# A change to a kernel

A Trainium2 kernel in raw Bass. Each change is traced through the code before it is run; then its result is given, and at the end why.

## The inputs

From the reference program:

~~~python
D_MODEL = 1024
BATCH = 1
SEQ = 1024
DEPTH = 1
CHUNK = 64
Q_BLOCK = 128
HEAD_DIM = 64
A_HEADS = 4
A_VDIM = 2 * HEAD_DIM
B_HEADS = 8
B_LEFT_CHUNKS = 8
B_BAND = (B_LEFT_CHUNKS + 1) * CHUNK
B_REL_CLIP = 128
C_HEADS = 8
T5_BUCKETS = 32
T5_MAX_DIST = 2048
N_BRANCH = 3
A_QK_W = A_HEADS * 2 * HEAD_DIM
A_V_W = A_HEADS * A_VDIM
B_W = B_HEADS * HEAD_DIM
C_W = C_HEADS * HEAD_DIM
IN_WIDTH = 2 * A_QK_W + A_V_W + 3 * B_W + 3 * C_W + C_HEADS + N_BRANCH * D_MODEL
D_FF = -(-8 * D_MODEL // (3 * 256)) * 256
RMS_EPS = 1e-6
NEG_INF = -1e30
kernel_name = "hybrid_gated_diff_band_forget_block"
_drawn_inputs = setup_inputs
def setup_inputs(seed: int = 0) -> dict:
    key = jax.random.key(seed)
    ks = jax.random.split(key, 20)
    f32 = jnp.float32
    nrm = lambda k, shape, s: jax.random.normal(k, shape, f32) * s
    return {
        "x": nrm(ks[0], (BATCH, SEQ, D_MODEL), 1.0),
        "norm_mix_g": 1.0 + nrm(ks[1], (DEPTH, D_MODEL), 0.05),
        "w_in": nrm(ks[2], (DEPTH, D_MODEL, IN_WIDTH), D_MODEL ** -0.5),
        "b_forget": jax.random.uniform(ks[3], (DEPTH, C_HEADS), f32, 2.0, 6.0),
        "diff_lambda": nrm(ks[4], (DEPTH, 4, HEAD_DIM), 0.1),
        "diff_subln_g": 1.0 + nrm(ks[5], (DEPTH, A_VDIM), 0.05),
        "t5_table": nrm(ks[6], (T5_BUCKETS, A_HEADS), 0.5),
        "b_rel_table": nrm(ks[7], (DEPTH, B_REL_CLIP + CHUNK, B_HEADS), 0.5),
        "w_br_a": nrm(ks[8], (DEPTH, A_V_W, D_MODEL), A_V_W ** -0.5),
        "w_br_b": nrm(ks[9], (DEPTH, B_W, D_MODEL), B_W ** -0.5),
        "w_br_c": nrm(ks[10], (DEPTH, C_W, D_MODEL), C_W ** -0.5),
        "w_out": nrm(ks[11], (DEPTH, D_MODEL, D_MODEL), D_MODEL ** -0.5),
        "norm_ffn_g": 1.0 + nrm(ks[12], (DEPTH, D_MODEL), 0.05),
        "w_gate_up": nrm(ks[13], (DEPTH, D_MODEL, 2 * D_FF), D_MODEL ** -0.5),
        "w_down": nrm(ks[14], (DEPTH, D_FF, D_MODEL), D_FF ** -0.5),
        "final_norm_g": 1.0 + nrm(ks[15], (D_MODEL,), 0.05),
    }
def setup_inputs(seed=0):
    import zlib
    import numpy as np
    out = dict(_drawn_inputs(seed))
    spreads = {}
    factors = {'diff_lambda': 50.801}
    for name, (base, spread) in spreads.items():
        noise = np.random.default_rng([zlib.crc32(name.encode()), seed]).standard_normal(out[name].shape)
        drawn = base * np.exp(spread * noise) if base else spread * noise
        out[name] = __import__('jax').numpy.asarray(drawn.astype(out[name].dtype))
    for name, factor in factors.items():
        out[name] = (out[name] * factor).astype(out[name].dtype)
    return out
~~~

## The kernel

This version passes the check below. Parts that the changes do not touch are left out, as marked.

~~~python
import math
from contextlib import ExitStack
import numpy as np
import concourse.bass as bass
from concourse import mybir
F32 = mybir.dt.float32
F32R = mybir.dt.float32r
ALU = mybir.AluOpType
ACT = mybir.ActivationFunctionType
AX = mybir.AxisListType
P = 128
D = 1024
T = 1024
KT = D // P
TT = T // P
HALF = 512
CHUNK = 64
HD = 64
A_HEADS, B_HEADS, C_HEADS = 4, 8, 8
BR_W = 512
BR_COLS = 3 * BR_W
BR_K = BR_W // P
N_BRANCH = 3
# ... lines 24 to 29 left out
D_FF = -(-8 * D // (3 * 256)) * 256
EPS = 1e-6
# ... lines 32 to 34 left out
UPB = UNITS // N_BRANCH
STEPS = 16
GROUPS = 8
BAND_TILES = 5
A_SPAN = T
B_SPAN = BAND_TILES * P
# ... lines 41 to 46 stand in the diff
    return 2 * (s // 4) + s % 2, s % 4 // 2
def tiles_of(branch, i):
    if branch == 1:
        first = max(0, i - BAND_TILES + 1)
        return first, i + 1 - first
# ... lines 52 to 66 left out
GROUP_PIECES = KT // PIECE_K
# ... lines 68 to 91 left out
def build(nc, x, norm_mix_g, w_in, b_forget, diff_lambda, diff_subln_g, t5_table, b_rel_table,
# ... lines 93 to 105 left out
    with ExitStack() as whole:
        sb = lambda name, shape, dt=F32: whole.enter_context(nc.sbuf_tensor(name, shape, dt))
        keep = dict(
# ... lines 109 to 112 left out
            h_hi=sb("h_hi", [P, KT, T], F32R), h_lo=sb("h_lo", [P, KT, T], F32R),
            bias=sb("bias", [P, 2, 2, T]),
            gate_first=sb("gate_first", [P, T]),
            w_raw=sb("w_raw", [P, 2, KT, P]),
            w_hi=sb("w_hi", [P, 2, KT, P], F32R), w_lo=sb("w_lo", [P, 2, KT, P], F32R),
        )
        keep["heads_stored"] = whole.enter_context(nc.semaphore("heads_stored"))
        ps = whole.enter_context(nc.psum_tensor("ps", [P, 8 * HALF], F32))
# ... lines 121 to 123 left out
        with ExitStack() as late:
            merged = late.enter_context(nc.sbuf_tensor("merged", [P, KT * T], F32))
            keep["act_hi"] = late.enter_context(nc.sbuf_tensor("act_hi", [P, BR_K, T], F32R))
            keep["act_lo"] = late.enter_context(nc.sbuf_tensor("act_lo", [P, BR_K, T], F32R))
            block_merge(nc, ps, keep, scratch, merged, w_in_k, (w_br_a, w_br_b, w_br_c), w_out)
            block_ffn(nc, ps, keep, merged, x_tiles, w_out, w_gate_up, w_down, final_norm_g, out)
def bank(ps, n, width=HALF, rows=P):
    return ps[0:rows, n * HALF:n * HALF + width]
def three_passes(nc, out, w_hi, w_lo, x_hi, x_lo, first, last):
    nc.tensor.matmul(out, w_hi, x_hi, start=first, stop=False)
    nc.tensor.matmul(out, w_hi, x_lo, start=False, stop=False)
    return nc.tensor.matmul(out, w_lo, x_hi, start=False, stop=last)
def block_norm(nc, ps, keep, scratch, x_tiles, norm_mix_g, w_in_k, b_forget, diff_lambda, diff_subln_g,
               t5_table, b_rel_table, norm_ffn_g, t5_onehot, rel_onehot):
    h_hi, h_lo = keep["h_hi"], keep["h_lo"]
    with ExitStack() as ctx:
        sb = lambda name, shape, dt=F32: ctx.enter_context(nc.sbuf_tensor(name, shape, dt))
        sem = lambda name: ctx.enter_context(nc.semaphore(name))
        ident = sb("ident", [P, P])
        x_all = sb("x_all", [P, TT, D])
        junk = sb("square_out", [P, 2, D])
        ssq, mean, root, inv, tmp = (sb(n, [P, TT]) for n in ("ssq", "mean", "root", "inv", "newton"))
        rstd = sb("rstd", [P, TT])
# ... lines 147 to 158 left out
        squared, mean_done, root_done, rstd_done = sem("squared"), sem("mean_done"), sem("root_done"), sem("rstd_done")
# ... lines 160 to 207 left out
        def _(act):
# ... lines 209 to 217 left out
            for half in range(2):
                for t in range(4 * half, 4 * half + 4):
# ... lines 220 to 222 left out
                    nc.scalar.activation(junk[:, t % 2, :], x_all[:, t, :], ACT.Square,
                                         accum_out=ssq[:, t:t + 1]).then_inc(squared, 1)
# ... lines 225 to 335 left out
def newton_rstd(nc, link, rstd, mean, root, inv, tmp):
    link(nc.vector.reciprocal(inv, root))
    link(nc.vector.tensor_tensor(tmp, inv, inv, ALU.mult))
    link(nc.vector.tensor_tensor(tmp, tmp, mean, ALU.mult))
    link(nc.vector.tensor_scalar(tmp, tmp, -0.5, 1.5, ALU.mult, ALU.add))
    link(nc.vector.tensor_tensor(rstd, inv, tmp, ALU.mult))
def block_attention(nc, ps, keep, scratch, w_in_k, w_br_b):
    h_hi, h_lo, ident = keep["h_hi"], keep["h_lo"], keep["ident_r"][:, :].bitcast(F32)
    with ExitStack() as ctx:
        sb = lambda name, shape, dt=F32: ctx.enter_context(nc.sbuf_tensor(name, shape, dt))
        sem = lambda name: ctx.enter_context(nc.semaphore(name))
# ... lines 347 to 351 left out
        w_raw, w_hi, w_lo = keep["w_raw"], keep["w_hi"], keep["w_lo"]
# ... lines 353 to 359 left out
        o_low = sb("o_low", [P, 2 * P])
# ... lines 361 to 366 left out
        w_hi_done, w_split = sem("w_hi_done"), sem("w_split")
# ... lines 368 to 403 left out
        PART = [1, 0, 2]
# ... lines 405 to 770 left out
        def _(pe):
            def piece(unit, n, slot):
                g, part = divmod(n, GROUP_PIECES)
                j = g // 2
                cols = slice((g % 2) * HALF, (g % 2 + 1) * HALF)
# ... lines 776 to 850 left out
            def times_v_bc(b, c, g):
# ... lines 852 to 857 left out
                for k in both + one:
                    lo = 0 if first + k <= i else P
                    hi = 2 * P if first + k >= tiles_of(b, i + 1)[0] else P
# ... lines 861 to 904 left out
def block_merge(nc, ps, keep, scratch, merged, w_in_k, w_br, w_out):
    h_hi, h_lo, ident = keep["h_hi"], keep["h_lo"], keep["ident_r"][:, :].bitcast(F32)
    with ExitStack() as ctx:
        sb = lambda name, shape, dt=F32: ctx.enter_context(nc.sbuf_tensor(name, shape, dt))
        sem = lambda name: ctx.enter_context(nc.semaphore(name))
        o_flat = keep["bias"].rearrange("p u m t -> p (u m t)")
        o_in = o_flat.rearrange("p (t f) -> p t f", t=TT)
        o_hi = [sb("o_hi", [P, BR_K, T], F32R), keep["act_hi"]]
        o_lo = [sb("o_lo", [P, BR_K, T], F32R), keep["act_lo"]]
        g_raw, g_hi, g_lo = (keep[n][:, 0, :, :] for n in ("w_raw", "w_hi", "w_lo"))
# ... lines 915 to 921 stand in the diff
        b_loaded, b_high, b_split = sem("branch_w_loaded"), sem("branch_w_hi"), sem("branch_w_split")
        squared, ssq_done, mean_done, root_done = sem("sub_squared"), sem("sub_ssq"), sem("sub_mean"), sem("sub_root")
        chain = sem("merge_chain")
        out_loaded, out_high, out_low = sem("w_out_loaded"), sem("w_out_hi"), sem("w_out_lo")
        m_high, m_low = sem("merged_first_hi"), sem("merged_first_lo")
        staged, turned, o_hi_done, o_lo_done = sem("heads_staged"), sem("o_turned"), sem("o_hi_done"), sem("o_lo_done")
        gate_ready, branch_ready = sem("gate_ready"), sem("branch_ready")
        sig_done, gated, summed = sem("sig_done"), sem("gated_done"), sem("merge_summed")
        ORDER = (1, 2, 0)
        TURNS = TT
        LAST = N_BRANCH * KT - 1
        def over_tiles(eng, b, body):
# ... lines 934 to 936 left out
            end = KT - 1 if b == N_BRANCH - 1 else KT
            with eng.Fori(2 if b == 0 else 1, end) as nt:
                body(nt, nt + KT * b)
            if end < KT:
                body(KT - 1, LAST)
        def flat(parts):
            return parts.rearrange("p k t -> p (k t)")
# ... lines 944 to 949 stand in the diff
            def load_c_heads():
                sp.wait_ge(keep["heads_stored"], 16 * (UNITS + 1))
                for u in range(UPB):
                    sp.wait_ge(o_lo_done, 2 * u + 2)
                    sp.dma_start(o_flat[:, u * T:(u + 1) * T], scratch["heads_bc"][1, u]).then_inc(c_loaded, 16)
            def load_a_heads():
                sp.wait_ge(o_lo_done, 2 * TURNS)
                sp.dma_start(o_in, scratch["heads_a"].rearrange("(t p) f -> p t f", p=P)).then_inc(a_loaded, 16)
            sp.dma_start(o_flat[:, EARLY_UNITS * T:].rearrange("p (u t) -> p u t", t=T),
                         scratch["heads_bc"][0, EARLY_UNITS:].rearrange("u p t -> p u t")).then_inc(b_rest_loaded, 16)
            for b in range(N_BRANCH):
                br = w_br[ORDER[b]][0].rearrange("(k p) n -> p k n", p=P)
                def slabs(nt, q):
                    if isinstance(q, int) and q <= 1:
                        sp.sem_inc(g_loaded, 16)
                    else:
                        if not isinstance(q, int):
                            sp.wait_ge(g_split, 1)
                        sp.wait_ge(g_split, q)
                        sp.dma_start(g_raw, w_in_k[:, :, bass.ds(nt * P + (GATE_COL + ORDER[b] * D), P)]).then_inc(g_loaded, 16)
                    if isinstance(q, int) and q == 0:
                        sp.sem_inc(b_loaded, 16)
                    else:
                        if not isinstance(q, int):
                            sp.wait_ge(b_split, 1)
                        sp.wait_ge(b_split, q)
                        sp.dma_start(b_raw, br[:, :, bass.ds(nt * P, P)]).then_inc(b_loaded, 16)
                    if isinstance(q, int) and q == 1:
# ... lines 978 to 987 stand in the diff
                act.wait_ge(g_loaded, 16 * q + 16)
                if not isinstance(q, int) or q:
                    act.wait_ge(gate_ready, 2 * q)
                nc.scalar.activation(g_hi, g_raw, ACT.Copy).then_inc(g_high, 1)
            def part_high(b, t):
                if b == 0 and t == 2 * EARLY_UNITS:
                    act.wait_ge(b_rest_loaded, 16)
                if b == 1 and isinstance(t, int) and t == 0:
                    act.wait_ge(c_loaded, 16 * UPB)
                nc.scalar.activation(flat(o_hi[b])[:, bass.ds(t * HALF, HALF)], o_flat[:, bass.ds(t * HALF, HALF)],
                                     ACT.Copy).then_inc(o_hi_done, 1)
            def o_high(b, t):
                if ORDER[b] != 0:
                    part_high(b, t)
                    return
                act.wait_ge(turned, t + 1)
                nc.scalar.activation(o_hi[b % 2][:, :, bass.ds(t * P, P)], turn_view(t), ACT.Copy,
                                     scale=keep["gain_sub"][:, :]).then_inc(o_hi_done, 1)
            def tile_body(b, nt, q):
                if isinstance(q, int) and q == 0:
# ... lines 1008 to 1044 stand in the diff
            def link(ins):
                chained[0] += 1
                ins.then_inc(chain, 1)
                dve.wait_ge(chain, chained[0])
            def gate_low(q):
                dve.wait_ge(g_high, q + 1)
                nc.vector.tensor_tensor(g_lo, g_raw, g_hi.bitcast(F32), ALU.subtract).then_inc(g_split, 1)
            def o_low(b, t):
                dve.wait_ge(o_hi_done, t + (TURNS * b + 1))
                if ORDER[b] != 0:
                    cols = bass.ds(t * HALF, HALF)
                    nc.vector.tensor_tensor(flat(o_lo[b])[:, cols], o_flat[:, cols], flat(o_hi[b])[:, cols].bitcast(F32),
                                            ALU.subtract).then_inc(o_lo_done, 1)
                    return
                part = o_lo[b % 2][:, :, bass.ds(t * P, P)]
                nc.vector.scalar_tensor_tensor(out=part, in0=turn_view(t), scalar=keep["gain_sub"][:, :],
# ... lines 1061 to 1076 stand in the diff
                newton_rstd(nc, link, rstd[:, :], mean[:, :], root[:, :], inv[:, :], tmp[:, :])
            def stage(t):
                dve.wait_ge(turned, t)
                src = o_in[:, bass.ds(t, 1), :].rearrange("p t f -> p (t f)")
                split = lambda ap: ap.rearrange("p (h f) -> p h f", h=A_HEADS)
                gains = rstd[:, bass.ds(t * A_HEADS, A_HEADS)].rearrange("p (h f) -> p h f", f=1)
                nc.vector.tensor_tensor(split(o_tile[:, :]), split(src), gains.to_broadcast([P, A_HEADS, P]),
                                        ALU.mult).then_inc(staged, 1)
            def tile_body(b, nt, q):
                if isinstance(q, int) and q == 0:
# ... lines 1087 to 1097 stand in the diff
                    split_first()
                elif not (isinstance(q, int) and q == 0):
                    gate_low(q + 1)
                for half in range(2):
                    dst = merged[:, bass.ds(nt * T + half * HALF, HALF)]
                    dve.wait_ge(sig_done, 2 * q + (half + 1))
                    dve.wait_ge(branch_ready, 2 * q + (half + 1))
                    nc.vector.tensor_tensor(prod[:, half, :] if b else dst, bank(ps, 2 + half), sig[:, half, :],
                                            ALU.mult).then_inc(gated, 1)
                    if b:
                        dve.wait_ge(gated, 2 * q + (half + 1))
                        nc.vector.tensor_tensor(dst, dst, prod[:, half, :], ALU.add).then_inc(summed, 1)
                if b == N_BRANCH - 2 and isinstance(nt, int):
                    norm_heads()
                if b == N_BRANCH - 2:
                    stage(nt)
# ... lines 1114 to 1123 stand in the diff
            for b in range(N_BRANCH):
                over_tiles(dve, b, lambda nt, q: tile_body(b, nt, q))
        @block.tensor
        def _(pe):
            def turn(t):
                pe.wait_ge(staged, t + 1)
                pe.wait_ge(o_lo_done, t + 2 * TURNS)
                for k in range(BR_K):
                    last = nc.tensor.transpose(turn_view(t)[:, k, :], o_tile[:, k * P:(k + 1) * P], ident[:, :])
                last.then_inc(turned, 1)
            def gate(q, halves=(0, 1)):
                pe.wait_ge(g_split, q + 1)
                for half in halves:
                    cols = slice(half * HALF, (half + 1) * HALF)
                    for k in range(KT):
                        last = three_passes(nc, bank(ps, half), g_hi[:, k, :], g_lo[:, k, :],
# ... lines 1140 to 1152 stand in the diff
                    turn(nt - 1)
                if isinstance(nt, int) and nt == 0:
                    pe.wait_ge(o_lo_done, TURNS * (b + 1))
                pe.wait_ge(b_split, q + 1)
                for half in range(2):
                    cols = slice(half * HALF, (half + 1) * HALF)
                    for k in range(BR_K):
                        last = three_passes(nc, bank(ps, 2 + half), b_hi[:, k, :], b_lo[:, k, :],
                                            o_hi[b % 2][:, k, cols], o_lo[b % 2][:, k, cols], k == 0, k == BR_K - 1)
# ... lines 1162 to 1167 stand in the diff
    PAIRS = FT // 2
    OUT_GROUPS = KT // 2
    OUTS = TT * 2
    with ExitStack() as ctx:
        sb = lambda name, shape, dt=F32: ctx.enter_context(nc.sbuf_tensor(name, shape, dt))
        sem = lambda name: ctx.enter_context(nc.semaphore(name))
        res = sb("residual", [P, TT, D])
        act_hi, act_lo = keep["act_hi"], keep["act_lo"]
        w_raw, gu_hi, gu_lo = (keep[n].rearrange("p s k n -> p s (k n)") for n in ("w_raw", "w_hi", "w_lo"))
# ... lines 1177 to 1183 stand in the diff
        gain_loaded = sem("gain_loaded")
        w_loaded = [sem("wf_loaded0"), sem("wf_loaded1")]
        w_hi_done, w_split = sem("wf_hi_done"), sem("wf_split4")
        m_hi, m_lo = sem("merged_hi"), sem("merged_lo")
        down_ready, added = sem("down_ready"), sem("res_added")
        squared, mean_done, root_done, scaled, turned, h2_hi, h2_lo = (sem("res_" + n) for n in
            ("squared", "mean_done", "root_done", "scaled", "turned", "h_hi", "h_lo"))
        chain = sem("res_chain")
# ... lines 1192 to 1197 stand in the diff
        out_tiles = out[0].rearrange("(t p) d -> p t d", p=P)
        G0, U0, G1, U1, D0, D1, D0_LAST, D1_LAST = range(8)
        w_hi = {kind: gu_hi[:, kind % 2, :] for kind in (G0, U0, G1, U1, D0_LAST, D1_LAST)} | {D0: down_hi[:, 0, :], D1: down_hi[:, 1, :]}
        w_lo = {kind: gu_lo[:, kind % 2, :] for kind in (G0, U0, G1, U1, D0_LAST, D1_LAST)} | {D0: down_lo[:, 0, :], D1: down_lo[:, 1, :]}
        FIRST = [(G0, 0), (U0, 0), (G1, 0), (U1, 0), (G0, 1)]
        SLABS_OUT = 2 * OUT_GROUPS
        BASE = SLABS_OUT + len(FIRST)
# ... lines 1205 to 1210 stand in the diff
                    for n, (kind, d) in enumerate(order)]
        FIRST_SLABS = [(kind, i, SLABS_OUT + n, (SLABS_OUT + n) % 2, (SLABS_OUT + n) // 2) for n, (kind, i) in enumerate(FIRST)]
        END = BASE + 6 * (PAIRS - 1) - 1
        LAST_SLABS = [(kind, PAIRS - 1, END + n, (END + n) % 2, (END + n) // 2) for n, kind in enumerate((D0_LAST, D1_LAST))]
        def over_pairs(eng, body):
            with eng.Fori(0, (PAIRS - 3) // 2) as it:
# ... lines 1217 to 1222 left out
        def _(sp):
            def load(kind, i, number, slot):
# ... lines 1225 to 1231 left out
                else:
                    col = (0 if kind in (G0, G1) else D_FF) + (P if kind in (G1, U1) else 0)
# ... lines 1234 to 1236 left out
            for number in range(SLABS_OUT):
                if number < 2:
                    sp.sem_inc(w_loaded[number], 16)
                else:
                    sp.wait_ge(w_split, number - 1)
                    sp.dma_start(w_raw[:, number % 2, :], out_w[number]).then_inc(w_loaded[number % 2], 16)
                if number < 4:
                    for t in (2 * number, 2 * number + 1):
                        sp.dma_start(res[:, t, :], x_tiles[:, t, :]).then_inc(res_loaded[t], 16)
                if number == 4:
                    sp.dma_start(gain, final_norm_g.rearrange("(o d) -> o d", o=1).to_broadcast([P, D])).then_inc(gain_loaded, 16)
            for kind, i, number, slot, _ in FIRST_SLABS:
                load(kind, i, number, slot)
            def pair_body(i, par, last):
                for kind, j, number, slot, _ in pair_slabs(i, last):
                    load(kind, j, number, slot)
# ... lines 1253 to 1262 stand in the diff
            elif kind in (D0_LAST, D1_LAST):
                eng.wait_ge(gate_ready if kind == D0_LAST else up_ready, 4 * PAIRS)
            elif kind in (G0, U0):
                if not isinstance(i, int) or i:
                    eng.wait_ge(gate_ready if kind == G0 else up_ready, 4 * i)
            else:
                eng.wait_ge(gate_ready if kind == G1 else up_ready, 4 * i + 2)
        @block.scalar
        def _(act):
            def split_hi(slab):
                kind, i, number, raw, loads = slab
# ... lines 1274 to 1276 left out
            def silu_part(i, j):
                for half in range(2):
# ... lines 1279 to 1282 left out
                    nc.scalar.activation(silu[:, half, :], bank(ps, half), ACT.Silu).then_inc(silu_done, 1)
            def hid_part(i, par, j):
                for half in range(2):
                    act.wait_ge(hid_done, 4 * i + (2 * j + half + 1))
                    nc.scalar.activation(act_hi[:, 2 * par + j, half * HALF:(half + 1) * HALF], hid[:, half, :], ACT.Copy).then_inc(hid_hi, 1)
            def square(t, col):
                if t >= 2:
                    act.wait_ge(squared, col - 1)
                nc.scalar.activation(junk[:, t % 2, :], res[:, t, :], ACT.Square, accum_out=ssq[:, col:col + 1]).then_inc(squared, 1)
            act.sem_inc(w_hi_done, 2)
            act.sem_inc(m_hi, 2)
            for n in range(2, 2 * OUT_GROUPS):
# ... lines 1295 to 1301 stand in the diff
            def take_squares(tiles, norm):
                for t in tiles:
                    act.wait_ge(added, OUTS * (OUT_GROUPS - 1 if norm == 0 else OUT_GROUPS + PAIRS - 1) + 2 * t + 2)
                    if t == 0 and norm == 0:
                        act.wait_ge(m_lo, 2 * OUT_GROUPS)
                    square(t, norm * TT + t)
            def take_root(half, norm):
# ... lines 1309 to 1314 stand in the diff
                    act.wait_ge(turned, g + 1)
                    nc.scalar.activation(h_hi[:, k, half * HALF:(half + 1) * HALF], turn_bank(g), ACT.Copy,
                                         scale=keep["gain_ffn"][:, k:k + 1]).then_inc(h2_hi, 1)
            take_squares(range(0, 4), 0)
            take_root(0, 0)
            take_squares(range(4, 6), 0)
            h_high(0)
            take_squares(range(6, 8), 0)
# ... lines 1323 to 1339 left out
                split_hi(slabs[4])
                silu_part(i, 1)
                if not last:
                    split_hi(slabs[5])
                hid_part(i, par, 1)
# ... lines 1345 to 1353 stand in the diff
            def link(ins):
                chained[0] += 1
                ins.then_inc(chain, 1)
                dve.wait_ge(chain, chained[0])
            def split_lo(slab):
                kind, i, number, raw, _ = slab
                dve.wait_ge(w_hi_done, number + 1)
                nc.vector.tensor_tensor(w_lo[kind], w_raw[:, raw, :], w_hi[kind].bitcast(F32),
                                        ALU.subtract).then_inc(w_split, 1)
            def add_group(group, outputs=range(OUTS)):
                for o in outputs:
                    t, c = divmod(o, 2)
                    cols = slice(c * HALF, (c + 1) * HALF)
                    dve.wait_ge(down_ready, OUTS * group + (o + 1))
                    nc.vector.tensor_tensor(res[:, t, cols], res[:, t, cols], bank(ps, 4 + o % 4), ALU.add).then_inc(added, 1)
            def hid_part(i, par, j):
# ... lines 1370 to 1376 left out
                for half in range(2):
                    cols = slice(half * HALF, (half + 1) * HALF)
# ... lines 1379 to 1382 left out
            def stats(half, norm):
                c = slice(norm * TT + 4 * half, norm * TT + 4 * half + 4)
                dve.wait_ge(squared, norm * TT + 4 * half + 4)
                nc.vector.tensor_scalar(mean[:, c], ssq[:, c], 1.0 / D, EPS, ALU.mult, ALU.add).then_inc(mean_done, 1)
                dve.wait_ge(mean_done, 2 * norm + half + 1)
                dve.wait_ge(root_done, 2 * norm + half + 1)
                newton_rstd(nc, link, rstd[:, c], mean[:, c], root[:, c], inv[:, c], tmp[:, c])
            def h_low(half, ks):
                for k in ks:
                    g = half * KT + k
                    part = (slice(None), k, slice(half * HALF, (half + 1) * HALF))
                    dve.wait_ge(h2_hi, g + 1)
                    nc.vector.scalar_tensor_tensor(out=h_lo[part], in0=turn_bank(g), scalar=keep["gain_ffn"][:, k:k + 1],
                                                   in1=h_hi[part].bitcast(F32), op0=ALU.mult, op1=ALU.subtract).then_inc(h2_lo, 1)
            def scale(half, tiles):
                for t in tiles:
                    if half:
                        dve.wait_ge(turned, KT)
                    nc.vector.tensor_scalar(normed[:, t, :], res[:, 4 * half + t, :], rstd[:, 4 * half + t:4 * half + t + 1],
                                            None, ALU.mult).then_inc(scaled, 1)
            dve.sem_inc(w_split, 2)
# ... lines 1404 to 1410 stand in the diff
                                        ALU.subtract).then_inc(m_lo, 1)
            for group in range(OUT_GROUPS - 1):
                n = 2 * group + 2
                between = {3: (split_out, n), 5: (split_merged, n), 7: (split_out, n + 1), 9: (split_merged, n + 1)}
                for o in range(OUTS):
                    if group == 0 and o % 2 == 0:
                        dve.wait_ge(res_loaded[o // 2], 16)
                    add_group(group, [o])
                    if o in between:
                        split, number = between[o]
                        split(number)
            group = OUT_GROUPS - 1
# ... lines 1423 to 1445 left out
            def pair_body(i, par, last):
# ... lines 1447 to 1451 left out
                if not last:
                    add_group(i + (OUT_GROUPS - 1))
                    split_lo(slabs[5])
                hid_part(i, par, 1)
            over_pairs(dve, pair_body)
            group = OUT_GROUPS + PAIRS - 2
            add_group(group, range(0, 4))
            split_lo(LAST_SLABS[0])
# ... lines 1460 to 1479 stand in the diff
                for o in outputs:
                    t, c = divmod(o, 2)
                    rows, cols = slice(t * P, (t + 1) * P), slice(c * HALF, (c + 1) * HALF)
                    if not isinstance(group, int) or group or o >= 4:
                        pe.wait_ge(added, OUTS * group + (o - 3))
                    for kk in range(2):
                        last = three_passes(nc, bank(ps, 4 + o % 4), a[kk][0][:, rows], a[kk][1][:, rows],
                                            w[kk][0][:, cols], w[kk][1][:, cols], kk == 0, kk == 1)
                    last.then_inc(down_ready, 1)
# ... lines 1489 to 1491 left out
            def up(slab, base_bank, ready, halves=(0, 1)):
                kind, i, number, _, _ = slab
# ... lines 1494 to 1496 left out
                for half in halves:
                    cols = slice(half * HALF, (half + 1) * HALF)
# ... lines 1499 to 1504 left out
            def turn(half, ks):
                pe.wait_ge(scaled, 4 * half + 4)
                for k in ks:
                    g = half * KT + k
                    if k >= 4:
                        pe.wait_ge(h2_lo, g - 3)
                    for j in range(4):
                        last = nc.tensor.transpose(turn_bank(g)[:, j * P:(j + 1) * P], normed[:, j, k * P:(k + 1) * P], ident[:, :])
                    last.then_inc(turned, 1)
            for kp in range(OUT_GROUPS):
# ... lines 1515 to 1522 stand in the diff
            turn(0, range(0, 4))
            down(OUT_GROUPS - 1, a, w, [14])
            turn(0, range(4, KT))
            down(OUT_GROUPS - 1, a, w, [15])
            pe.wait_ge(h2_lo, KT)
            up(FIRST_SLABS[0], 0, gate_ready, [0])
# ... lines 1529 to 1571 left out
    data = {name: inputs[name] for name in _INS} | {"t5_onehot": t5_onehot(), "rel_onehot": rel_onehot()}
# ... lines 1573 to 1580 left out
~~~

## The check

Each version is built for the chip and then run in the instruction-level simulator with its race detector on. The run must end, and the outputs must be finite and agree with the reference within bounds. A version can fail by a data race, a semaphore race, a deadlock, NaN or inf, wrong values, a read of memory that it has not written, or a refusal by the build. The simulator fills memory that was never written with NaN and refuses most reads of bytes that still belong to an earlier tile. The race detector takes semaphore waits and drains, with what follows from them, as order. Queue order serves between TensorE's matmuls and transposes, except in the row-tile case below; on another engine it does not order a compute instruction's write after an earlier compute instruction's read, whatever the distance. It also counts as data races, when nothing orders them, two engines on one PSUM bank and 32-partition quadrant, reads included; two matmuls from different row tiles of one tiling mode into one bank and quadrant; and two Pool instructions in which different Q7 cores both read or both write the same 16 partitions, the cores being counted from each operand's start partition. A wait on an engine's compute instruction covers its earlier compute instructions. Most reads of SBUF or PSUM bytes last written under another tensor's name are refused, padding included.

## Change 1, to the kernel above

~~~diff
--- before.py
+++ after.py
@@ -41,6 +41,7 @@
 A_VEC = A_SPAN + P - 1
 B_VEC = B_SPAN + P - 1
 EARLY_UNITS = 2
+OUTS_EARLY = 4
 def place_of(branch, s):
     if branch == 0:
         return divmod(s, 2)
@@ -915,7 +916,7 @@
         b_raw, b_hi, b_lo = (keep[n][:, 1, 0:BR_K, :] for n in ("w_raw", "w_hi", "w_lo"))
         sig, prod = sb("gate_sigmoid", [P, 2, HALF]), sb("gated", [P, 2, HALF])
         o_tile = sb("heads_tile", [P, BR_W])
-        sq = sb("sub_square", [P, TT * P])
+        sq = sb("sub_square", [P, 2, BR_W])
         ssq, mean, root, inv, tmp, rstd = (sb("sub_" + n, [P, TT * A_HEADS]) for n in ("ssq", "mean", "root", "inv", "tmp", "rstd"))
         b_rest_loaded, c_loaded, a_loaded = sem("b_heads_loaded"), sem("c_heads_loaded"), sem("a_heads_loaded")
         g_loaded, g_high, g_split = sem("gate_w_loaded"), sem("gate_w_hi"), sem("gate_w_split")
@@ -944,6 +945,7 @@
         def turn_view(t):
             return bank(ps, 4 + t % 4 if isinstance(t, int) else 4).rearrange("p (k f) -> p k f", k=BR_K)
         out_w = w_out[0].rearrange("(k p) n -> k p n", p=P)
+        out_raw = [o_flat[:, n * D:(n + 1) * D] for n in range(2)]
         block = ctx.enter_context(nc.Block())
         @block.sync
         def _(sp):
@@ -978,10 +980,11 @@
                         load_c_heads()
                     if isinstance(q, int) and q == KT:
                         load_a_heads()
+                    if isinstance(q, int) and q == 2 * KT:
+                        sp.wait_ge(staged, TURNS)
+                        for n in range(2):
+                            sp.dma_start(out_raw[n], out_w[n]).then_inc(out_loaded, 16)
                 over_tiles(sp, b, slabs)
-            for slot, used in enumerate((g_split, b_split)):
-                sp.wait_ge(used, LAST + 1)
-                sp.dma_start(keep["w_raw"][:, slot, :, :].rearrange("p k n -> p (k n)"), out_w[slot]).then_inc(out_loaded, 16)
         @block.scalar
         def _(act):
             def gate_hi(q):
@@ -1008,37 +1011,42 @@
                     gate_hi(1)
                     for t in range(TURNS):
                         o_high(0, t)
-                if b and isinstance(nt, int) and nt == 0:
+                if b == N_BRANCH - 2 and isinstance(nt, int) and nt == 0:
                     o_high(b, TURNS - 1)
                 if not isinstance(q, int) or q:
                     act.wait_ge(b_loaded, 16 * q + 16)
                     act.wait_ge(branch_ready, 2 * q)
                     nc.scalar.activation(b_hi, b_raw, ACT.Copy).then_inc(b_high, 1)
+                if isinstance(q, int) and q == LAST:
+                    act.wait_ge(summed, 2 * KT + 4)
+                    act.wait_ge(out_loaded, 32)
+                    for k in range(2):
+                        nc.scalar.activation(keep["act_hi"][:, 2 + k, :], merged[:, k * T:(k + 1) * T], ACT.Copy).then_inc(m_high, 1)
+                        nc.scalar.activation(keep["act_hi"][:, k, :], out_raw[k], ACT.Copy).then_inc(out_high, 1)
                 for half in range(2):
                     act.wait_ge(gate_ready, 2 * q + (half + 1))
                     if not isinstance(q, int) or q:
                         act.wait_ge(gated, 2 * q + (half - 1))
                     src = keep["gate_first"][:, half * HALF:(half + 1) * HALF] if isinstance(q, int) and q == 0 else bank(ps, half)
                     nc.scalar.activation(sig[:, half, :], src, ACT.Sigmoid).then_inc(sig_done, 1)
+                    if b == N_BRANCH - 1 and isinstance(nt, int) and nt == 0 and half == 0:
+                        o_high(b, TURNS - 1)
                 if b < N_BRANCH - 1 and not (isinstance(nt, int) and nt == 0):
                     o_high(b + 1, nt - 1)
                 if not (isinstance(q, int) and q in (0, LAST)):
                     gate_hi(q + 1)
                 if b == N_BRANCH - 2 and isinstance(nt, int):
+                    act.wait_ge(a_loaded, 16)
+                    for t in range(TT):
+                        if t >= 2:
+                            act.wait_ge(ssq_done, t - 1)
+                        nc.scalar.activation(sq[:, t % 2, :], o_in[:, t, :], ACT.Square).then_inc(squared, 1)
                     act.wait_ge(mean_done, 1)
                     nc.scalar.activation(root[:, :], mean[:, :], ACT.Sqrt).then_inc(root_done, 1)
             act.sem_inc(g_high, 1)
             act.sem_inc(b_high, 1)
             for b in range(N_BRANCH):
                 over_tiles(act, b, lambda nt, q: tile_body(b, nt, q))
-            for k in range(2):
-                if k == 0:
-                    act.wait_ge(gate_ready, 2 * LAST + 2)
-                    act.wait_ge(summed, 2 * KT + 4)
-                nc.scalar.activation(h_hi[:, k, :], merged[:, k * T:(k + 1) * T], ACT.Copy).then_inc(m_high, 1)
-                act.wait_ge(out_loaded, 32)
-                nc.scalar.activation(keep["act_hi"][:, k, :], keep["w_raw"][:, k, :, :].rearrange("p k n -> p (k n)"),
-                                     ACT.Copy).then_inc(out_high, 1)
         @block.vector
         def _(dve):
             chained = [0]
@@ -1061,16 +1069,11 @@
                                                in1=o_hi[b % 2][:, :, bass.ds(t * P, P)].bitcast(F32),
                                                op0=ALU.mult, op1=ALU.subtract).then_inc(o_lo_done, 1)
             def norm_heads():
-                dve.wait_ge(a_loaded, 16)
-                ssq_v = ssq[:, :].rearrange("p (t h) -> p t h", h=A_HEADS)
-                for h in range(A_HEADS):
-                    part = o_in[:, :, h * P:(h + 1) * P]
-                    if h:
-                        dve.wait_ge(ssq_done, h)
-                    nc.vector.tensor_tensor(sq[:, :].rearrange("p (t f) -> p t f", f=P), part, part, ALU.mult).then_inc(squared, 1)
-                    dve.wait_ge(squared, h + 1)
-                    nc.vector.tensor_reduce(ssq_v[:, :, h], sq[:, :].rearrange("p (t f) -> p t f", f=P), AX.X, ALU.add).then_inc(ssq_done, 1)
-                dve.wait_ge(ssq_done, A_HEADS)
+                for t in range(TT):
+                    dve.wait_ge(squared, t + 1)
+                    nc.vector.tensor_reduce(ssq[:, t * A_HEADS:(t + 1) * A_HEADS], sq[:, t % 2, :].rearrange("p (h f) -> p h f", f=P),
+                                            AX.X, ALU.add).then_inc(ssq_done, 1)
+                dve.wait_ge(ssq_done, TT)
                 nc.vector.tensor_scalar(mean[:, :], ssq[:, :], 1.0 / P, EPS, ALU.mult, ALU.add).then_inc(mean_done, 1)
                 dve.wait_ge(mean_done, 1)
                 dve.wait_ge(root_done, 1)
@@ -1087,11 +1090,13 @@
                     gate_low(1)
                     for t in range(TURNS):
                         o_low(0, t)
-                if b and isinstance(nt, int) and nt == 0:
+                if b == N_BRANCH - 2 and isinstance(nt, int) and nt == 0:
                     o_low(b, TURNS - 1)
                 if not isinstance(q, int) or q:
                     dve.wait_ge(b_high, q + 1)
                     nc.vector.tensor_tensor(b_lo, b_raw, b_hi.bitcast(F32), ALU.subtract).then_inc(b_split, 1)
+                if b == N_BRANCH - 1 and isinstance(nt, int) and nt == 0:
+                    o_low(b, TURNS - 1)
                 if b < N_BRANCH - 1 and not (isinstance(nt, int) and nt == 0):
                     o_low(b + 1, nt - 1)
                 if isinstance(q, int) and q == LAST:
@@ -1114,10 +1119,10 @@
             def split_first():
                 for k in range(2):
                     dve.wait_ge(m_high, k + 1)
-                    nc.vector.tensor_tensor(h_lo[:, k, :], merged[:, k * T:(k + 1) * T], h_hi[:, k, :].bitcast(F32),
-                                            ALU.subtract).then_inc(m_low, 1)
+                    nc.vector.tensor_tensor(keep["act_lo"][:, 2 + k, :], merged[:, k * T:(k + 1) * T],
+                                            keep["act_hi"][:, 2 + k, :].bitcast(F32), ALU.subtract).then_inc(m_low, 1)
                     dve.wait_ge(out_high, k + 1)
-                    nc.vector.tensor_tensor(keep["act_lo"][:, k, :], keep["w_raw"][:, k, :, :].rearrange("p k n -> p (k n)"),
+                    nc.vector.tensor_tensor(keep["act_lo"][:, k, :], out_raw[k],
                                             keep["act_hi"][:, k, :].bitcast(F32), ALU.subtract).then_inc(out_low, 1)
             dve.sem_inc(g_split, 1)
             dve.sem_inc(b_split, 1)
@@ -1140,13 +1145,15 @@
                                             h_hi[:, k, cols], h_lo[:, k, cols], k == 0, k == KT - 1)
                     last.then_inc(gate_ready, 1)
             def tile_body(b, nt, q):
-                if b == N_BRANCH - 1 and isinstance(nt, int) and nt == 0:
-                    turn(TURNS - 1)
                 if isinstance(q, int) and q == 0:
                     pe.sem_inc(gate_ready, 2)
                     gate(1, [0])
                 elif isinstance(q, int) and q == 1:
                     gate(1, [1])
+                elif b == N_BRANCH - 1 and isinstance(nt, int) and nt == 0:
+                    gate(q, [0])
+                    turn(TURNS - 1)
+                    gate(q, [1])
                 else:
                     gate(q)
                 if b == N_BRANCH - 2 and not (isinstance(nt, int) and nt == 0):
@@ -1162,6 +1169,18 @@
                     last.then_inc(branch_ready, 1)
             for b in range(N_BRANCH):
                 over_tiles(pe, b, lambda nt, q: tile_body(b, nt, q))
+            pe.wait_ge(m_low, 2)
+            pe.wait_ge(out_low, 2)
+            for o in range(OUTS_EARLY):
+                first_outputs(nc, ps, keep, o)
+def first_outputs(nc, ps, keep, o):
+    t, c = divmod(o, 2)
+    act_hi, act_lo = keep["act_hi"], keep["act_lo"]
+    rows, cols = slice(t * P, (t + 1) * P), slice(c * HALF, (c + 1) * HALF)
+    for kk in range(2):
+        last = three_passes(nc, bank(ps, 4 + o % 4), act_hi[:, 2 + kk, rows], act_lo[:, 2 + kk, rows],
+                            act_hi[:, kk, cols], act_lo[:, kk, cols], kk == 0, kk == 1)
+    return last
 def block_ffn(nc, ps, keep, merged, x_tiles, w_out, w_gate_up, w_down, final_norm_g, out):
     h_hi, h_lo, ident = keep["h_hi"], keep["h_lo"], keep["ident_r"][:, :].bitcast(F32)
     FT = D_FF // P
@@ -1177,7 +1196,8 @@
         down_hi, down_lo = sb("w_down_hi", [P, 2, D], F32R), sb("w_down_lo", [P, 2, D], F32R)
         silu, hid = (keep["bias"][:, 0, m, :].rearrange("p (h t) -> p h t", h=2) for m in range(2))
         gain = keep["bias"][:, 1, 0, :]
-        ssq, mean, root, inv, tmp, rstd = (sb("res_" + n, [P, 2 * TT]) for n in ("ssq", "mean", "root", "inv", "tmp", "rstd"))
+        mean, root, inv, tmp, rstd = (sb("res_" + n, [P, 2 * TT]) for n in ("mean", "root", "inv", "tmp", "rstd"))
+        ssq = sb("res_ssq", [P, 2 * TT + 1])
         normed = merged[:, 0:4 * D].rearrange("p (t d) -> p t d", t=4)
         junk = merged[:, 4 * D:6 * D].rearrange("p (t d) -> p t d", t=2)
         res_loaded = [sem(f"res_loaded{t}") for t in range(TT)]
@@ -1192,6 +1212,7 @@
         gate_ready, up_ready, silu_done, hid_done, hid_hi, hid_lo = (sem(n) for n in
             ("ffn_gate_ready", "ffn_up_ready", "silu_done", "hid_done", "hid_hi", "hid_lo"))
         final_done, out_stored = sem("final_done"), sem("out_stored")
+        gained, rstd_done, act_final, ssq_joined = sem("gained"), sem("last_rstd"), sem("act_final"), sem("ssq_joined")
         gate_w = w_gate_up[0].rearrange("(k p) n -> p k n", p=P)
         out_w = w_out[0].rearrange("(k p) n -> k p n", p=P)
         down_w = w_down[0].rearrange("(k p) n -> p k n", p=P)
@@ -1205,6 +1226,8 @@
         assert BASE % 2 == 1
         def turn_bank(g):
             return bank(ps, 4 * (g // KT) + g % 4)
+        def out_slab(n):
+            return (h_hi[:, n - 2, :], h_lo[:, n - 2, :]) if n in (2, 3) else (act_hi[:, n % 4, :], act_lo[:, n % 4, :])
         def pair_slabs(i, last=False):
             order = [(U0, 0), (D0, -1), (D1, -1), (G1, 0), (U1, 0)] + ([] if last else [(G0, 1)])
             return [(kind, i + d, 6 * i + (BASE - 6 + n), (BASE + n) % 2, 3 * i + (BASE - 6 + n) // 2)
@@ -1253,10 +1276,16 @@
             over_pairs(sp, pair_body)
             for kind, i, number, slot, _ in LAST_SLABS:
                 load(kind, i, number, slot)
-            for t in range(TT):
+            for t in range(TT - 2):
                 sp.wait_ge(final_done, t + 1)
                 sp.dma_start(out_tiles[:, t, :], res[:, t, :]).then_inc(out_stored, 16)
-            sp.wait_ge(out_stored, 16 * TT)
+            for half in range(2):
+                cols = slice(half * HALF, (half + 1) * HALF)
+                sp.wait_ge(final_done, TT - 1 + half)
+                sp.dma_start(out_tiles[:, TT - 1, cols], res[:, TT - 1, cols]).then_inc(out_stored, 16)
+            sp.wait_ge(act_final, 1)
+            sp.dma_start(out_tiles[:, TT - 2, :], res[:, TT - 2, :]).then_inc(out_stored, 16)
+            sp.wait_ge(out_stored, 16 * (TT + 1))
         def slot_free(eng, kind, i):
             if kind in (D0, D1):
                 eng.wait_ge(down_ready, OUTS * i + OUTS * OUT_GROUPS)
@@ -1295,7 +1324,7 @@
                 act.wait_ge(w_loaded[n % 2], 16 * (n // 2 + 1))
                 if n >= 4:
                     act.wait_ge(down_ready, OUTS * (n // 2 - 1))
-                nc.scalar.activation(act_hi[:, n % 4, :], w_raw[:, n % 2, :], ACT.Copy).then_inc(w_hi_done, 1)
+                nc.scalar.activation(out_slab(n)[0], w_raw[:, n % 2, :], ACT.Copy).then_inc(w_hi_done, 1)
                 nc.scalar.activation(h_hi[:, n, :], merged[:, n * T:(n + 1) * T], ACT.Copy).then_inc(m_hi, 1)
             split_hi(FIRST_SLABS[0])
             split_hi(FIRST_SLABS[1])
@@ -1309,6 +1338,9 @@
                 c = slice(norm * TT + 4 * half, norm * TT + 4 * half + 4)
                 act.wait_ge(mean_done, 2 * norm + half + 1)
                 nc.scalar.activation(root[:, c], mean[:, c], ACT.Sqrt).then_inc(root_done, 1)
+            def take_last_root(number, lo, hi):
+                act.wait_ge(mean_done, number + 1)
+                nc.scalar.activation(root[:, lo:hi], mean[:, lo:hi], ACT.Sqrt).then_inc(root_done, 1)
             def h_high(half):
                 for k in range(KT):
                     g = half * KT + k
@@ -1345,9 +1377,22 @@
             over_pairs(act, pair_body)
             for slab in LAST_SLABS:
                 split_hi(slab)
+            take_squares(range(0, 4), 1)
+            take_root(0, 1)
+            take_squares(range(4, 6), 1)
+            take_last_root(3, TT + 4, TT + 6)
+            take_squares(range(6, 7), 1)
             for half in range(2):
-                take_squares(range(4 * half, 4 * half + 4), 1)
-                take_root(half, 1)
+                col = 2 * TT - 1 + half
+                act.wait_ge(added, OUTS * (OUT_GROUPS + PAIRS - 1) + OUTS - 1 + half)
+                act.wait_ge(squared, col - 1)
+                nc.scalar.activation(junk[:, 1, half * HALF:(half + 1) * HALF], res[:, TT - 1, half * HALF:(half + 1) * HALF], ACT.Square,
+                                     accum_out=ssq[:, col:col + 1]).then_inc(squared, 1)
+            take_last_root(4, TT + 6, TT + 8)
+            act.wait_ge(gained, 1)
+            act.wait_ge(rstd_done, 1)
+            nc.scalar.activation(res[:, TT - 2, :], normed[:, 0, :], ACT.Copy,
+                                 scale=rstd[:, 2 * TT - 2:2 * TT - 1]).then_inc(act_final, 1)
         @block.vector
         def _(dve):
             chained = [0]
@@ -1404,7 +1449,8 @@
             dve.sem_inc(m_lo, 2)
             def split_out(n):
                 dve.wait_ge(w_hi_done, n + 1)
-                nc.vector.tensor_tensor(act_lo[:, n % 4, :], w_raw[:, n % 2, :], act_hi[:, n % 4, :].bitcast(F32), ALU.subtract).then_inc(w_split, 1)
+                hi, lo = out_slab(n)
+                nc.vector.tensor_tensor(lo, w_raw[:, n % 2, :], hi.bitcast(F32), ALU.subtract).then_inc(w_split, 1)
             def split_merged(n):
                 dve.wait_ge(m_hi, n + 1)
                 nc.vector.tensor_tensor(h_lo[:, n, :], merged[:, n * T:(n + 1) * T], h_hi[:, n, :].bitcast(F32),
@@ -1460,20 +1506,38 @@
             add_group(group, range(4, 6))
             split_lo(LAST_SLABS[1])
             add_group(group, range(6, OUTS))
-            def finish(t):
-                nc.vector.scalar_tensor_tensor(out=res[:, t, :], in0=res[:, t, :], scalar=rstd[:, TT + t:TT + t + 1],
-                                               in1=gain, op0=ALU.mult, op1=ALU.mult).then_inc(final_done, 1)
+            def finish(t, cols=slice(0, D)):
+                nc.vector.scalar_tensor_tensor(out=res[:, t, cols], in0=res[:, t, cols], scalar=rstd[:, TT + t:TT + t + 1],
+                                               in1=gain[:, cols], op0=ALU.mult, op1=ALU.mult).then_inc(final_done, 1)
+            def last_stats(number, lo, hi):
+                nc.vector.tensor_scalar(mean[:, lo:hi], ssq[:, lo:hi], 1.0 / D, EPS, ALU.mult, ALU.add).then_inc(mean_done, 1)
+                dve.wait_ge(mean_done, number + 1)
+                dve.wait_ge(root_done, number + 1)
+                newton_rstd(nc, link, rstd[:, lo:hi], mean[:, lo:hi], root[:, lo:hi], inv[:, lo:hi], tmp[:, lo:hi])
             group = OUT_GROUPS + PAIRS - 1
             add_group(group, range(0, 10))
             dve.wait_ge(gain_loaded, 16)
             stats(0, 1)
-            for t in range(4):
+            for t in range(3):
                 add_group(group, [10 + t])
                 finish(t)
-            add_group(group, [14, 15])
-            stats(1, 1)
-            for t in range(4, TT):
-                finish(t)
+            dve.wait_ge(squared, TT + 6)
+            last_stats(3, TT + 4, TT + 6)
+            add_group(group, [13])
+            finish(3)
+            dve.wait_ge(added, OUTS * group + 14)
+            nc.vector.tensor_tensor(normed[:, 0, :], res[:, TT - 2, :], gain, ALU.mult).then_inc(gained, 1)
+            add_group(group, [14])
+            finish(4)
+            add_group(group, [15])
+            finish(5)
+            dve.wait_ge(squared, 2 * TT + 1)
+            nc.vector.tensor_tensor(ssq[:, 2 * TT - 1:2 * TT], ssq[:, 2 * TT - 1:2 * TT], ssq[:, 2 * TT:2 * TT + 1], ALU.add).then_inc(ssq_joined, 1)
+            dve.wait_ge(ssq_joined, 1)
+            last_stats(4, TT + 6, TT + 8)
+            dve.sem_inc(rstd_done, 1)
+            finish(TT - 1, slice(0, HALF))
+            finish(TT - 1, slice(HALF, D))
         @block.tensor
         def _(pe):
             def down(group, a, w, outputs=range(OUTS)):
@@ -1515,8 +1579,14 @@
                 pe.wait_ge(w_split, 2 * kp + 2)
                 pe.wait_ge(m_lo, 2 * kp + 2)
                 ns = (2 * kp, 2 * kp + 1)
+                if kp == 0:
+                    pe.sem_inc(down_ready, OUTS_EARLY)
+                    for o in range(OUTS_EARLY, OUTS):
+                        pe.wait_ge(added, o - 3)
+                        first_outputs(nc, ps, keep, o).then_inc(down_ready, 1)
+                    continue
                 a = [(h_hi[:, n, :], h_lo[:, n, :]) for n in ns]
-                w = [(act_hi[:, n % 4, :], act_lo[:, n % 4, :]) for n in ns]
+                w = [out_slab(n) for n in ns]
                 if kp < OUT_GROUPS - 1:
                     down(kp, a, w)
             down(OUT_GROUPS - 1, a, w, range(0, 14))
~~~

### Trace

1. The hunks, in order.
- `OUTS_EARLY = 4` is added.
- `sq` becomes [P, 2, 512], the same bytes. `out_raw` names two 1024-column slices of `o_flat` (`bias`).
- SP loads `out_w[0..1]` into `out_raw` at q = 16, after `staged` 8.
- ACT moves `o_high(2, 7)` behind the first sigmoid, makes `m_high`/`out_high` copies into `act_hi` at q = 23, and squares the A heads.
- DVE reduces per tile, moves `o_low(2, 7)`, and splits into `act_lo`.
- PE puts `turn(7)` between the gate halves and issues outputs 0..3 into banks 4..7.
- FFN: `ssq` gets 17 columns, four semaphores are added, `out_slab` sends n = 2, 3 to `h_hi`/`h_lo` slots 0, 1, and kp 0 uses `first_outputs`. The final norm is regrouped, tile 6 finishes on ACT, and tile 7 is stored in halves.

2. A-head squares at q = 8. SP loads `o_in` after `o_lo_done` 16: eight from b 0, seven from `o_low(1, 0..6)`, one from `o_low(1, 7)`. ACT waits `a_loaded` 16. Does a square overwrite `sq` too early? t = 2 waits `ssq_done` 1, which is the reduce of t = 0; t = 7 waits 6, the reduce of t = 5. DVE waits `squared` t + 1 and writes `ssq` columns 4t..4t+3, the layout that `stage` uses. ACT has already issued both sigmoids and `gate_hi(9)`, so DVE reaches `norm_heads` and there is no cycle. DVE lost its `a_loaded` wait, but its `stage` reads come after `squared` 8, and ACT had waited for the load.

3. Can the load into `out_raw` overwrite live heads? `stage(0..7)` gives `staged` 8 at q = 15. Every DVE read of `o_in` precedes that, and the ACT squares completed before the reduces. C-head reads ended before `o_lo_done` 16. Could SP block the work that makes `staged` 8? The slabs for q = 16 are issued before the wait; `stage(7)` needs `turn(6)` at q = 15, whose slabs are older, and `gate_low(16)` ahead of it on DVE needs the gate slab for q = 16. Bytes and name stay `bias`.

4. `turn(7)` at q = 16. PE runs `gate(q, [0])` after `g_split` 17, then waits `staged` 8 and `o_lo_done` 7 + 16 = 23, which is 16 plus `o_low(2, 0..6)`. It writes bank 7. ACT waits `gate_ready` 33 and `gated` 31, does the sigmoid, then waits `turned` 8. DVE has issued `b_split` 17 and waits `o_hi_done` 24. No party needs gate half 1 first. PE's branch matmuls wait `o_lo_done` 24, which DVE reaches. ACT's write to `o_hi[0]` follows `branch_ready` 32, past b 0's matmuls. DVE reads bank 7 only after `o_hi_done`, so ACT and DVE do not meet there.

5. Is bank 0 safe without a direct wait? `g_split` 17 follows `gate_hi(16)`, which ACT issued after both sigmoids of q = 15. A wait on that engine covers the earlier ones.

6. ACT at q = 23. `summed` 20 is 16 from b 1 plus tiles 0 and 1 of b 2, so `merged` columns 0..2047 are final. `out_loaded` 32 is both DMAs in full. `act_hi` is `o_hi[1]`, last read by b 1 matmuls; `branch_ready` 46 is waited just before. DVE's `act_lo` writes follow `m_high` 1, which carries the same wait. ACT produces m, out, m, out and DVE consumes in that order, before either needs the last sigmoid. The removed `gate_ready` 2 * LAST + 2 wait protected `h_hi`, no longer written here.

7. PE then waits `m_low` 2 and `out_low` 2. Outputs 0..3 take banks 4..7. Old readers of 4 and 7 were ACT and DVE turns, which precede those DVE increments. `start` on kk 0 begins each bank. Operands are `act` slots 2, 3 by rows and 0, 1 by columns: merged and `w_out`, matching `down`.

8. Do outputs 0..3 survive into FFN with order? `pe.sem_inc(down_ready, 4)` is no completion signal for them. The block boundary must order them. FFN already reads `merged` on ACT from n = 2 with no wait on DVE's final merge sums, so this design relies on the full block join; nothing printed shows an incomplete join. kp 0 adds twelve increments, giving 16. o = 4 waits `added` 1 before reusing bank 4, o = 15 waits 12.

9. `out_slab`. n = 2, 3 go to `h` slots 0, 1, which no merged slab uses now. n = 4, 5 go to `act` 0, 1 after `down_ready` 16, past kp 0. n = 6, 7 overwrite `act` 2, 3 after 32. The low halves follow `w_hi_done`. Later `h_high(0)` writes slots 0, 1 after `turned`, which PE issues after kp 1. Outputs 14 and 15 of kp 3 read slots 6, 7 at rows 896..1023, outside half 0.

10. Final norm counts. `squared` is 8 from norm 0, then tiles 0..6 to 15, halves to 17. DVE adds 0..9, needs 12, adds 10..12, then needs 14 (tiles 4, 5, ready from `added` 12). Output 13 frees tile 6; 14 and 15 free tile 7's halves. `mean_done` and `root_done` run 3, 4, 5 against waits 3, 4, 5 on both sides. No cycle.

11. Half squares write `junk` slot 1, last used by tile 5 (14th square); the waits are 14 and 15. Column 16 exists because `ssq` has 17. The join waits for 17, and `last_stats` waits for `ssq_joined`.

12. ACT's tile 6: is its in-place write ordered after its own square's read? The wait `squared` 15 in the second half covers it. DVE's read of `res` tile 6 is covered by `gained`; that read waited `added` 14 of the group. `rstd_done` follows `link`'s wait on the last Newton write. `normed[:, 0, :]` had its last transposes before `h2_hi` 16, which DVE waited for in norm 0. The scale is column 14, and [P, 1] scaling of Copy is legal.

13. Stores. `final_done` is 6 for tiles 0..5, then 7 and 8 for tile 7's halves; SP waits exactly those. `act_final` guards tile 6. Nine DMAs make 144 = 16 * (TT + 1).

14. No printed line leaves a fault. The riskiest new access is DVE's read of banks 4..7 written in the previous block, behind a bare `sem_inc`; the block join closes it. Next is ACT's overwrite of `res` tile 6, closed by `act.wait_ge(squared, col - 1)` at 15. The forecast is a pass.

Verdict before the run: it passes the check (chance of passing: 88 in 100).

### Result

The version passed the check. It also gave the right result on a Trainium2 chip.

## Why change 1 passed

A near version read memory that it had not written, or went out of bounds:

~~~text
RuntimeError: Attempt to read data for sbuf tensor res_mean (id: 85) accessed memory that's potentially conflicting with
  - o_low (line 346, 
~~~

From that version to this one:

~~~diff
--- before.py
+++ after.py
@@ -1381,5 +1381,5 @@
             take_root(0, 1)
             take_squares(range(4, 6), 1)
-            take_last_root(2, TT + 4, TT + 6)
+            take_last_root(3, TT + 4, TT + 6)
             take_squares(range(6, 7), 1)
             for half in range(2):
@@ -1387,7 +1387,7 @@
                 act.wait_ge(added, OUTS * (OUT_GROUPS + PAIRS - 1) + OUTS - 1 + half)
                 act.wait_ge(squared, col - 1)
-                nc.scalar.activation(junk[:, half, 0:HALF], res[:, TT - 1, half * HALF:(half + 1) * HALF], ACT.Square,
+                nc.scalar.activation(junk[:, 1, half * HALF:(half + 1) * HALF], res[:, TT - 1, half * HALF:(half + 1) * HALF], ACT.Square,
                                      accum_out=ssq[:, col:col + 1]).then_inc(squared, 1)
-            take_last_root(3, TT + 6, TT + 8)
+            take_last_root(4, TT + 6, TT + 8)
             act.wait_ge(gained, 1)
             act.wait_ge(rstd_done, 1)
@@ -1523,7 +1523,8 @@
                 finish(t)
             dve.wait_ge(squared, TT + 6)
-            last_stats(2, TT + 4, TT + 6)
+            last_stats(3, TT + 4, TT + 6)
             add_group(group, [13])
             finish(3)
+            dve.wait_ge(added, OUTS * group + 14)
             nc.vector.tensor_tensor(normed[:, 0, :], res[:, TT - 2, :], gain, ALU.mult).then_inc(gained, 1)
             add_group(group, [14])
@@ -1534,5 +1535,5 @@
             nc.vector.tensor_tensor(ssq[:, 2 * TT - 1:2 * TT], ssq[:, 2 * TT - 1:2 * TT], ssq[:, 2 * TT:2 * TT + 1], ALU.add).then_inc(ssq_joined, 1)
             dve.wait_ge(ssq_joined, 1)
-            last_stats(3, TT + 6, TT + 8)
+            last_stats(4, TT + 6, TT + 8)
             dve.sem_inc(rstd_done, 1)
             finish(TT - 1, slice(0, HALF))
~~~

The easiest place to break is the regrouped final norm, where both engines count `mean_done` by hand. By the code, norm 0 brings `mean_done` to 2 and `stats(0, 1)` to 3. The first `last_stats` brings it to 4 and the second to 5. `take_last_root(3, TT + 4, TT + 6)` waits for 4, so columns 12 and 13 of `mean` are written before the Sqrt reads them. `take_last_root(4, ...)` waits for 5.

The near version passed 2 and 3, so its waits were for 3 and 4. The value 3 is already reached by `stats(0, 1)`, which writes only columns 8 to 11. The message names a read of `res_mean` bytes that still belong to `o_low`, which fits columns not yet written. That the reader is the first late Sqrt is likely; the message names no instruction.

The near diff closes two more gaps, whose failures were not run separately. `junk[:, 0, 0:HALF]` was written after a wait for `squared` 14, while tile 6's square, the 15th, also writes slot 0. The DVE read of `res` tile 6 had no wait on output 13's add. The first is a write after a write on ACT, the second a read after a write on DVE, each with only queue order between the two accesses; the check takes waits as order, and its queue-order allowance is for TensorE.

The trace in hindsight. Step 10 decided it: `mean_done` and `root_done` at 3, 4, 5 against waits for 3, 4, 5, which is the numbering that the near version had wrong. Steps 11 and 12 also close the `junk` slot and the `added` 14 wait.

Step 8 assumed that the block join orders outputs 0 to 3 before the bare `sem_inc`. The pass settles that for the simulator, and the correct chip result agrees. Step 12's claim about the last transposes of `normed` rests partly on left-out calls of `h_low`.

To carry over. When a shared statistics step is split into more parts, recount the semaphore from its first increment and check that each hand-numbered wait needs the increment that writes exactly the columns read. Then check the scratch slots and operand waits of each new part.
